# A change to a kernel

A Trainium2 kernel in raw Bass. Each change is traced through the code before it is run; then its result is given, and at the end why.

## The inputs

From the reference program:

~~~python
D_MODEL = 1024
BATCH = 1
SEQ = 4096
DEPTH = 1
DEC_BATCH = 8
DEC_SEQ = 16
PAST_LEN = 1024
CHUNK = 64
SSD_WIDTH = D_MODEL // 2
SSD_HEAD_DIM = 64
SSD_HEADS = SSD_WIDTH // SSD_HEAD_DIM
SSD_GROUPS = 2
SSD_HEADS_PER_GROUP = SSD_HEADS // SSD_GROUPS
SSD_STATE = 128
CONV_WIDTH = 4
CONV_DIM = SSD_WIDTH + 2 * SSD_GROUPS * SSD_STATE
GMLP_WIDTH = D_MODEL - SSD_WIDTH
GMLP_GROUPS = 8
GMLP_GROUP_DIM = GMLP_WIDTH // GMLP_GROUPS
GMLP_CHUNK = 128
IN_PROJ = SSD_WIDTH + CONV_DIM + SSD_HEADS + 2 * GMLP_WIDTH
N_EXPERT_GROUPS = 4
EXPERTS_PER_GROUP = 8
N_EXPERTS = N_EXPERT_GROUPS * EXPERTS_PER_GROUP
TOP_K_IN_GROUP = 2
D_EXPERT = 256
MOE_BLOCK = 128
EPS = 1e-6
kernel_name = "hybrid_ssd_gmlp_hmoe_stream_step"
~~~

The reference program's inputs, by name, type and shape:

~~~text
x_prompt: float32 [1, 4096, 1024]
x_sample: float32 [8, 16, 1024]
cache_conv: float32 [1, 8, 3, 1024]
state_ssm: float32 [1, 8, 8, 64, 128]
norm1_g: float32 [1, 1024]
w_in: float32 [1, 1024, 2568]
conv_w: float32 [1, 4, 1024]
conv_b: float32 [1, 1024]
dt_bias: float32 [1, 8]
a_log: float32 [1, 8]
d_skip: float32 [1, 8]
ssm_norm_g: float32 [1, 512]
ln_v_g: float32 [1, 512]
ln_v_b: float32 [1, 512]
w_spatial: float32 [1, 8, 128, 128]
b_spatial: float32 [1, 8, 128]
w_out: float32 [1, 1024, 1024]
norm2_g: float32 [1, 1024]
w_router_group: float32 [1, 1024, 4]
b_router_group: float32 [1, 4]
w_router_expert: float32 [1, 1024, 32]
b_router_expert: float32 [1, 32]
w_gate: float32 [1, 32, 1024, 256]
w_up: float32 [1, 32, 1024, 256]
w_down: float32 [1, 32, 256, 1024]
final_norm_g: float32 [1024]
~~~

## The kernel

This version passes the check below. Parts that the changes do not touch are left out, as marked.

~~~python
from contextlib import ExitStack
import concourse.bass as bass
from concourse import mybir
F32 = mybir.dt.float32
I32 = mybir.dt.int32
U32 = mybir.dt.uint32
ALU = mybir.AluOpType
ACT = mybir.ActivationFunctionType
AX = mybir.AxisListType
P = 128
D = 1024
KD = D // P
SEQ = 4096
NP = SEQ // P
NT = NP + 1
T = NT * P
SB, SL = 8, 16
H, HD = 8, 64
G, N = 2, 128
W = H * HD
CD = W + 2 * G * N
CB = CD // P
CW = 4
INP = W + CD + H + 2 * W
COL_Z, COL_X, COL_DT, COL_GU, COL_GV = 0, W, W + CD, W + CD + H, W + CD + H + W
NG, EG = 4, 8
NE = NG * EG
DE = 256
NR = NG + NE
R_G1, R_CBIAS, R_CW = 0, KD, KD + CB
R_BSP = R_CW + CW * CB
R_SG = R_BSP + H
R_BSS = R_SG + W // P
NROW = R_BSS + H
N_ROWS = 6
N_CONST = 3 + 2 + 3 + 2 + 1
W_GROUPS = ((COL_X, 512), (COL_X + 512, 512 + H), (COL_GU, 512), (COL_GV, 512), (COL_Z, 512))
NINIT = NE * T // P // 8
NBLK = 2 * T // P + NE
EPS = 1e-6
ARTANH = (2.000000007681758, 0.6666632164140268, 0.40024595229739224, 0.27965157758356346, 0.28157778304302755)
BIG = 1e30
class Steps:
    def __init__(self, eng, sem, fence=lambda n, k: None):
        self.eng, self.sem, self.base, self.n, self.fence = eng, sem, 0, 0, fence
    def inc(self, ins):
        self.n += 1
        ins.then_inc(self.sem, 1)
    def wait(self):
        self.eng.wait_ge(self.sem, self.base + self.n)
        self.fence(self.base, 0)
    def link(self, ins):
        self.inc(ins)
        self.wait()
    def loop_begin(self, per_turn):
        self.before, self.per_turn = self.base + self.n, per_turn
    def loop_at(self, turn):
        self.base, self.n = turn * self.per_turn + self.before, 0
    def loop_end(self, turns):
        assert self.n == self.per_turn, (self.n, self.per_turn)
        self.base, self.n = self.before + turns * self.per_turn, 0
def after(eng, sem, n):
    if isinstance(n, int) and n <= 0:
        return
    eng.wait_ge(sem, n)
DVE_TURN, POOL_TURN = 100, 32
GB = 4
WSLOTS = 4
def build(nc, x_prompt, x_sample, cache_conv, state_ssm, norm1_g, w_in, conv_w, conv_b, dt_bias, a_log,
# ... lines 70 to 73 left out
    with ctx:
        def sb(name, shape, dt=F32):
            return ctx.enter_context(nc.sbuf_tensor(name, shape, dt))
        def ps(name, shape):
            return ctx.enter_context(nc.psum_tensor(name, shape, F32))
        def sem(name):
            return ctx.enter_context(nc.semaphore(name))
        x2_d = nc.dram_tensor("x2_rows", [T + P, D], F32).ap()
        h2_d = nc.dram_tensor("h2_rows", [T + P, D], F32).ap()
        slot_d = nc.dram_tensor("slot_tokens", [NE * T + P, 2], F32).ap()
        W_IN = KD * INP
        ARENA = W_IN + KD * D
        arena = sb("arena", [P, ARENA])
# ... lines 87 to 97 left out
        neg_half = sb("neg_half", [P, 2])
        tok_id = sb("tok_id", [P, 1])
        g2_b = sb("g2_b", [P, D])
        lng_b = sb("lng_b", [P, W])
        lnb_b = sb("lnb_b", [P, W])
# ... lines 103 to 111 left out
        x_res = [sb(f"x_res{u}", [P, D]) for u in range(2)]
        hT = [sb(f"hT{u}", [P, KD, P]) for u in range(2)]
        xbc = sb("xbc", [P, CD])
        xT = sb("xT", [P, CB, P + CW - 1])
# ... lines 116 to 118 left out
        gu = [sb("gu", [P, W])] * 2
# ... lines 120 to 130 left out
        h2 = sb("h2", [P, D])
# ... lines 132 to 142 left out
        sq = sb("sq", [P, 4])
        rs = sb("rs", [P, 8])
# ... lines 145 to 154 left out
        slots_f = slots[:, :].bitcast(F32)
        spare = sb("spare", [P, 4])
# ... lines 157 to 161 left out
        tok_i = sb("tok_i", [P, P], I32)
        wt = sb("wt", [P, P])
        hb2 = [gv[:, 0:DE], gv[:, DE:2 * DE]]
        PB = [ps(f"PB{u}", [P, 512]) for u in range(2)]
        TB = [ps(f"TB{u}", [P, 4, P]) for u in range(2)]
        SS = ps("SS", [P, 2, 512])
        YB = ps("YB", [P, 512])
        MB = ps("MB", [P, 512])
# ... lines 170 to 174 left out
        names = """consts w_scaled eout_a cols_full cols_out ws_full ws_out
# ... lines 176 to 184 left out
            smp_zero smp_cache_T smp_cache_out smp_ws_T smp_ws_out smp_st_T smp_st_out smp_masks smp_dec_full
            smp_dec_out smp_new stateT_full stateT_out
            tab_cols tab_rows rows_ready lists_T lists_out tables gx_T gx_out0 gx_out1 gu_full silu_out hb_ready hbT_full hbT_out
            dn_full dn_out0 dn_out1 fin_sq fin_r fin_out""".split()
        s = {n: sem(n) for n in names}
        x_loaded = [sem(f"x_loaded{u}") for u in range(2)]
        res_loaded = [sem(f"res_loaded{u}") for u in range(2)]
# ... lines 192 to 194 left out
        x2_stored, h2_stored = sem("x2_stored"), sem("h2_stored")
        convp_stored, convs_stored, ssm_stored = (sem(n) for n in ("convp_stored", "convs_stored", "ssm_stored"))
        smp_loaded = sem("smp_loaded")
        w_loaded, wd_loaded = sem("w_loaded"), sem("wd_loaded")
        lists_loaded = sem("lists_loaded")
        gathered = [sem(f"gathered{n}") for n in range(GB)]
        added = sem("added")
        fx_loaded = [sem(f"fx_loaded{r}") for r in range(4)]
        fy_stored = [sem(f"fy_stored{u}") for u in range(2)]
        gf_loaded, pool_fin, slots_set = (sem(n) for n in ("gf_loaded", "pool_fin", "slots_set"))
        dve_step, pool_step = sem("dve_step"), sem("pool_step")
        x_tiles = x_prompt.rearrange("a (t p) d -> (a t) p d", p=P)
        y_tiles = y_prompt.rearrange("a (t p) d -> (a t) p d", p=P)
        x2_tiles = x2_d.rearrange("(t p) d -> t p d", p=P)
        h2_tiles = h2_d.rearrange("(t p) d -> t p d", p=P)
        def at_tile(tiles, t):
            if isinstance(t, int):
                return tiles[t, :, :]
            return tiles[bass.ds(t, 1), :, :].rearrange("a p d -> (a p) d")
        def input_tile(t):
            if isinstance(t, int) and t == NP:
                return x_sample.rearrange("b l d -> (b l) d")
            return at_tile(x_tiles, t)
        used = [0]
        def take(n):
            used[0] += n
            assert used[0] <= ARENA, used[0]
            return arena[:, used[0] - n:used[0]]
        CMW = SB * (P + SL)
# ... lines 224 to 234 left out
        used[0] = 0
        WSLOT = KD * 2 * DE + 2 * D
        SLOT_AT = [(k + WSLOTS - 1) % WSLOTS * WSLOT for k in range(WSLOTS)]
        SLOT = [arena[:, a:a + WSLOT] for a in SLOT_AT]
        assert sample_end <= SLOT_AT[0], sample_end
        FB = 4
        x_row = [take(D) for _ in range(FB)]
        used[0] = WSLOTS * WSLOT
        gf_b = take(D)
        fin_o = [take(D) for _ in range(2)]
        fin_s = take(D)
        def half(b):
            return slice(4 * b, 4 * b + 4)
        def flat(ap):
            return ap.rearrange("p a b -> p (a b)")
        class Turn:
# ... lines 251 to 257 left out
        def over_tiles(eng, turn, steps=None, per_turn=0):
# ... lines 259 to 279 left out
        def block_of(t):
            return lambda c: t[:, c * P:(c + 1) * P]
# ... lines 282 to 404 left out
        def pe_sample_setup(pe):
            pe.wait_ge(smp_loaded, 16 * (SB + 2))
            pe.wait_ge(s["state_ready"], NP + 1)
            R = SB * (CW - 1)
# ... lines 409 to 546 left out
        def act_x2sq(act, i, j, u):
            act.wait_ge(s["x2_half"], 2 * (i + 1))
            after(act, h2_stored, 16 * i)
            after(act, s["h2T_full"], 2 * i)
            nc.scalar.activation(h2[:, :], x_res[u][:, :], ACT.Square, accum_out=sq[:, 1:2]).then_inc(s["x2sq_ready"], 1)
        def act_xsq(act, j, u):
            act.wait_ge(x_loaded[u], 16 * (j + 1))
            nc.scalar.activation(flat(hT[u][:, :, :]), x_in[u][:, :], ACT.Square, accum_out=sq[:, 0:1]).then_inc(s["xsq_ready"], 1)
        def act_xT(act, t, u):
            for b in range(2):
                act.wait_ge(s["xT_full"], 2 * t + 1 + b)
                nc.scalar.activation(hT[u][:, half(b), :], TB[b][:, :, :], ACT.Copy).then_inc(s["xT_out"], 1)
        def act_h2T(act, i):
            for b in range(2):
                act.wait_ge(s["h2T_full"], 2 * i - 1 + b)
                nc.scalar.activation(tT[:, half(b), :], TB[b][:, :, :], ACT.Copy).then_inc(s["h2T_out"], 1)
        def act_sample_setup(act):
            R = SB * (CW - 1)
# ... lines 565 to 580 left out
        def act_phase1(act):
            for u in range(2):
                if u == 1:
                    act.wait_ge(s["xr_ready"], 1)
                act_xsq(act, 0, u)
                act_xT(act, u, u)
            act.wait_ge(s["proj0"], 1)
            nc.scalar.activation(xbc[:, 0:512], PB[0][:, :], ACT.Copy).then_inc(s["xbc0_out"], 1)
            act.wait_ge(s["proj1"], 1)
            nc.scalar.activation(xbc[:, 512:], PB[1][:, :], ACT.Copy).then_inc(s["xbc1_out"], 1)
            act.wait_ge(s["proj_gu"], 1)
            nc.scalar.activation(gu[0][:, :], PB[0][:, :], ACT.Gelu_apprx_tanh).then_inc(s["gu_out"], 1)
            act.wait_ge(s["proj_gv"], 1)
            nc.scalar.activation(gv[:, :], PB[1][:, :], ACT.Gelu_apprx_tanh).then_inc(s["gv_out"], 1)
            act.wait_ge(const_loaded, 16 * N_CONST)
            nc.scalar.activation(aneg_b[:, :], alog_b, ACT.Exp).then_inc(s["eout_a"], 1)
            act.wait_ge(s["dtneg_ready"], 1)
            nc.scalar.activation(dtw[:, 2, :], dtw[:, 1, :], ACT.Exp).then_inc(s["dtexp_ready"], 1)
            act.wait_ge(s["proj_z"], 1)
            nc.scalar.activation(zz[0][:, :], PB[1][:, :], ACT.Copy).then_inc(s["z_out"], 1)
            over_tiles(act, lambda tn: act_turn(act, tn))
        V = nc.vector
        def per_head(ap):
            return ap.rearrange("p (h a) -> p h a", a=1).broadcast_to([P, H, HD])
        def heads(ap):
            return ap.rearrange("p (h d) -> p h d", h=H)
# ... lines 607 to 706 left out
        def over(mask, n):
            return mask[:, :].rearrange("p (a t) -> p a t", a=1).broadcast_to([P, n, P])
        def dve_scale_x(dve, t, u):
            dve.wait_ge(s["xr_ready"], t + 1)
            V.tensor_scalar(x_in[u][:, :], x_in[u][:, :], rs[:, 0:1], None, ALU.mult).then_inc(s["x_scaled"], 1)
# ... lines 712 to 753 left out
        def dve_slots(dve, st, i):
# ... lines 755 to 769 left out
            st.link(V.scalar_tensor_tensor(out=rt[:, 1:2], in0=k2, scalar=float(T), in1=p2, op0=ALU.mult, op1=ALU.add))
            after(dve, scattered, 32 * (i - 1))
            st.inc(V.tensor_scalar(slots[:, 0:2], rt[:, 0:2], float(NE * T), None, ALU.add))
            for k, weight in enumerate((w1, w2)):
                st.inc(V.tensor_copy(slots_f[:, 2 + 2 * k:3 + 2 * k], tok_id[:, :]))
                st.inc(V.tensor_copy(slots_f[:, 3 + 2 * k:4 + 2 * k], weight))
            st.wait()
            V.tensor_scalar(tok_id[:, :], tok_id[:, :], float(P), None, ALU.add).then_inc(s["slots_ready"], 1)
            dve.wait_ge(s["slots_ready"], i)
        def dve_sample_masks(dve, st):
# ... lines 780 to 800 left out
        def dve_phase1(dve):
            st = Steps(dve, dve_step)
            V.memset(xT[:, :, 0:CW - 1], 0.0).then_inc(s["halo_saved"], 1)
            st.inc(V.memset(carry[:, :], 0.0))
            V.memset(state[:, :], 0.0).then_inc(s["state_ready"], 1)
            dve_scale_x(dve, 0, 0)
            dve_scale_x(dve, 1, 1)
            dve.wait_ge(s["cols_full"], 1)
            V.tensor_copy(cols[:, :], MB[:, 0:NROW]).then_inc(s["cols_out"], 1)
            dve.wait_ge(s["consts"], 1)
            st.link(V.tensor_scalar(place_i, place_i, P - 1, None, ALU.bitwise_and))
            V.tensor_scalar(slot_init[:, :, 0], place_i, float(T), None, ALU.add).then_inc(slots_set, 1)
            dve.wait_ge(s["cols_out"], 1)
            for g, (c, n) in enumerate(W_GROUPS):
                dve.wait_ge(win_loaded[g], 16)
                for k in range(KD):
                    ins = V.tensor_scalar(w_in_sb[:, k, c:c + n], w_in_sb[:, k, c:c + n], cols[:, R_G1 + k:R_G1 + k + 1], None, ALU.mult)
                ins.then_inc(s["w_scaled"], 1)
            dve.wait_ge(s["eout_a"], 1)
            st.link(V.tensor_scalar(aneg_b[:, :], aneg_b[:, :], -1.0, None, ALU.mult))
            dve_dt(dve, st, 0)
            dve_v(dve, st, 0)
            dve.wait_ge(s["ws_full"], 1)
            for b in range(2):
                V.tensor_tensor(wsT[:, half(b), :], SS[:, b, :].rearrange("p (h t) -> p h t", h=4), over(tri, 4),
                                ALU.mult).then_inc(s["ws_out"], 1)
            dve.wait_ge(wout_loaded, 16)
            for k in range(W // P):
                ins = V.tensor_scalar(w_out_sb[:, k, :], w_out_sb[:, k, :], cols[:, R_SG + k:R_SG + k + 1], None, ALU.mult)
            ins.then_inc(s["w_scaled"], 1)
            over_tiles(dve, lambda tn: dve_turn(dve, st, tn), st, DVE_TURN)
            return st
        def fence(n, k):
            if not isinstance(n, int):
                nc.gpsimd.tensor_tensor(spare[:, k:k + 1], neg_half[:, 0:1], neg_half[:, 0:1], ALU.mult)
        def root(pool, st, out, in_, scale, n):
            st.link(nc.gpsimd.tensor_scalar(out, in_, scale, EPS, ALU.mult, ALU.add))
            return nc.gpsimd.tensor_tensor(out, out, neg_half[:, 0:n], ALU.pow)
# ... lines 839 to 864 left out
        def pool_v(pool, st, t):
            pool.wait_ge(s["bn_ready"], t + 1)
            fence(t, 1)
            root(pool, st, rs[:, 4:5], mv[:, 1:2], 1.0, 1).then_inc(s["vr_ready"], 1)
# ... lines 869 to 896 left out
        def pool_phase1(pool):
            g = nc.gpsimd
            st = Steps(pool, pool_step, fence)
            def select(out, in_, op, fill, base, pattern, mult):
                st.link(g.affine_select(out=out, in_=in_, compare_op=op, fill=fill, base=base, pattern=pattern,
                                        channel_multiplier=mult))
            st.inc(g.memset(neg_half[:], -0.5))
            st.inc(g.memset(ident[:], 0.0))
            st.inc(g.memset(ones[:], 1.0))
            st.inc(g.memset(row_s[:], 1.0))
            st.link(g.memset(slot_init[:], 0))
            select(ident[:], ident[:], ALU.not_equal, 1.0, 0, [[-1, P]], 1)
            select(tri[:], ones[:], ALU.is_ge, 0.0, 0, [[1, P]], -1)
            select(stri[:], ones[:], ALU.is_gt, 0.0, 0, [[1, P]], -1)
            q_of = blk_s[:].rearrange("p (q l) -> p q l", q=SB)
            select(row_s[:], row_s[:], ALU.is_ge, 0.0, 0, [[-SL, SB]], 1)
            select(row_s[:], row_s[:], ALU.is_ge, 0.0, SL - 1, [[SL, SB]], -1)
            select(q_of, ones[:].rearrange("p (q l) -> p q l", q=SB), ALU.is_ge, 0.0, 0, [[-SL, SB], [0, SL]], 1)
            select(q_of, q_of, ALU.is_ge, 0.0, SL - 1, [[SL, SB], [0, SL]], -1)
            st.link(g.tensor_tensor(tri_s[:], tri[:], blk_s[:], ALU.mult))
            st.inc(g.iota(iota_i[:, 0:NG], pattern=[[1, NG]], base=-NG, channel_multiplier=0))
            st.inc(g.iota(iota_i[:, NG:NR], pattern=[[1, NE]], base=-NE, channel_multiplier=0))
            st.inc(g.iota(place_i, pattern=[[1, NINIT]], base=0, channel_multiplier=NINIT % P))
            st.link(g.iota(iota_i[:, NR:NR + 1], pattern=[[1, 1]], base=0, channel_multiplier=1))
            st.inc(g.tensor_copy(iota_g[:], iota_i[:, 0:NG]))
            st.inc(g.tensor_copy(iota_e[:], iota_i[:, NG:NR]))
            st.inc(g.tensor_copy(tok0[:], iota_i[:, NR:NR + 1]))
            g.tensor_copy(tok_id[:], iota_i[:, NR:NR + 1]).then_inc(s["consts"], 1)
            for t in range(2):
                pool.wait_ge(s["xsq_ready"], t + 1)
                if t == 1:
                    pool.wait_ge(s["x_scaled"], 1)
                root(pool, st, rs[:, 0:1], sq[:, 0:1], 1.0 / D, 1).then_inc(s["xr_ready"], 1)
            pool_dt(pool, st, 0)
            pool_v(pool, st, 0)
            over_tiles(pool, lambda tn: pool_turn(pool, st, tn), st, POOL_TURN)
            return st
        def sp_turn(sp, tn):
# ... lines 935 to 939 left out
            if tn.prev:
                sp.wait_ge(s["h2_ready"], i)
                sp.dma_start(at_tile(x2_tiles, i - 1), x_res[v][:, :]).then_inc(x2_stored, 16)
                sp.dma_start(at_tile(h2_tiles, i - 1), h2[:, :]).then_inc(h2_stored, 16)
            if tn.end:
                sp.dma_start(at_tile(x2_tiles, NT), x_res[v][:, :]).then_inc(x2_stored, 16)
                sp.dma_start(at_tile(h2_tiles, NT), h2[:, :]).then_inc(h2_stored, 16)
            if tn.next:
                after(sp, x2_stored, 16 * i)
                sp.dma_start(x_res[v][:, :], input_tile(i + 1)).then_inc(res_loaded[v], 16)
            if isinstance(i, int) and i == NP - 1:
                sp.wait_ge(s["xbc1_out"], NP)
                sp.dma_start(conv_prompt[0, 0, :, :], xbc[P - CW + 1:, :]).then_inc(convp_stored, 16)
                sp.wait_ge(s["dt_done"], NT)
                sp.dma_start(cache_sb[0:SB * (CW - 1), :], cache_conv.rearrange("a q l c -> (a q l) c")).then_inc(smp_loaded, 16)
# ... lines 955 to 965 left out
        def store_states(sp):
            sp.wait_ge(s["smp_new"], 8)
            sp.dma_start(ssm_sample.rearrange("a q (b h) d n -> (h d) (a q) b n", b=4), st_old).then_inc(ssm_stored, 16)
            sp.wait_ge(s["stateT_out"], 1)
            sp.dma_start(ssm_prompt.rearrange("a q (b h) d n -> (h d) (a q b) n", b=4),
                         tmp[:, :].rearrange("p (b n) -> p b n", b=4)).then_inc(ssm_stored, 16)
# ... lines 972 to 974 left out
            def small(dst, src, loaded=const_loaded):
                sp.dma_start(dst, src).then_inc(loaded, 16)
                count[loaded] += 1
# ... lines 978 to 1009 left out
        TAB_SLOT, TAB_NTH, TAB_EXPERT, TAB_PEND = 0, 1, 2, 3
        hTb = xdt[:, 0:2 * P].rearrange("p (k t) -> p k t", k=2)
        silu_g = [ycat[:, 0:DE], ycat[:, DE:2 * DE]]
        YBv = YB[:, 0:2 * P].rearrange("p (k t) -> p k t", k=2)
        list_rows = h2[:, 0:2 * P]
        g_buf = [x_in[0][:, :], x_in[1][:, :], flat(xc[:, :, :]), flat(dec[:, :, :])]
        y_buf = [x_res[0][:, :], x_res[1][:, :], flat(tT[:, :, :]), flat(wsT[:, :, :])]
        SURE = 2 * T // P // 2
        PAIRS = NBLK // 2
        def entry(eng, row, at, low, high):
            return eng.value_load(tab[0:1, row, at:at + 1], min_val=low, max_val=high)
        def pairs_used(eng):
            return eng.value_load(misc[0:1, 0:1], min_val=SURE, max_val=PAIRS)
        def over_pairs(eng, step):
            used = pairs_used(eng)
            for j in range(PAIRS):
                if j < SURE:
                    step(2 * j)
                    step(2 * j + 1)
                else:
                    with eng.If(j < used):
                        step(2 * j)
                        step(2 * j + 1)
            return used
        def dve_tables(dve, st):
# ... lines 1035 to 1077 left out
            dve.wait_ge(s["tab_rows"], 1)
            V.tensor_copy(tab[0:1, :, :], MB[0:1, :].rearrange("p (a b) -> p a b", a=4)).then_inc(s["tables"], 1)
            dve.wait_ge(s["lists_T"], 1)
            V.tensor_copy(tok_i[:, :], PB[1][:, 0:P]).then_inc(s["lists_out"], 1)
            V.tensor_copy(wt[:, :], PB[1][:, P:2 * P]).then_inc(s["lists_out"], 1)
        def load_row(sp, q, r):
            sp.dma_start(x_row[r], at_tile(x2_tiles, FB * q + r)).then_inc(fx_loaded[r], 16)
        def sp_phase2(sp):
            def of(x, e):
                return x[0, e, :, :] if isinstance(e, int) else x[0, bass.ds(e, 1), :, :].rearrange("a k n -> (a k) n")
            def load_gate_up(e, slot):
                gup = SLOT[slot][:, 0:KD * 2 * DE].rearrange("p (k n) -> p k n", k=KD)
                sp.dma_start(gup[:, :, 0:DE], of(w_gate, e).rearrange("(k p) n -> p k n", p=P)).then_inc(w_loaded, 16)
                sp.dma_start(gup[:, :, DE:], of(w_up, e).rearrange("(k p) n -> p k n", p=P)).then_inc(w_loaded, 16)
            def load_down(e, slot):
                dn = SLOT[slot][:, KD * 2 * DE:].rearrange("p (k n) -> p k n", k=2)
                sp.dma_start(dn, of(w_down, e).rearrange("(k p) n -> p k n", p=P)).then_inc(w_loaded, 16)
            sp.wait_ge(s["x2_half"], 2 * NT)
            load_gate_up(0, 0)
            load_down(0, 0)
            store_states(sp)
            sp.wait_ge(s["tables"], 1)
            sp.wait_ge(ssm_stored, 32)
            experts = sp.value_load(misc[0:1, 1:2], min_val=1, max_val=NE)
            for k in range(1, NE):
                with sp.If(k < experts):
                    expert = entry(sp, TAB_EXPERT, k, 0, NE - 1)
                    sp.wait_ge(w_loaded, 48 * k)
                    if k >= WSLOTS:
                        before = entry(sp, TAB_PEND, k - WSLOTS, 1, NBLK + 1)
                        sp.wait_ge(s["gu_full"], before)
                        load_gate_up(expert, k % WSLOTS)
                        sp.wait_ge(s["dn_full"], before)
                        load_down(expert, k % WSLOTS)
                    else:
                        load_gate_up(expert, k)
                        load_down(expert, k)
            sp.dma_start(gf_b, final_norm_g.rearrange("(a n) -> a n", a=1).broadcast_to([P, D])).then_inc(gf_loaded, 16)
        def pool_phase2(pool):
            pool.wait_ge(s["rows_ready"], 1)
            pool.wait_ge(scattered, 32 * NT)
            pool.wait_ge(h2_stored, 16 * (NT + 1))
            nc.gpsimd.indirect_dma_start(out=list_rows, out_offset=None, in_=slot_d.rearrange("(r n) a -> r (n a)", n=P),
                                         in_offset=bass.IndirectOffsetOnAxis(ap=row_i[:, 0:1], axis=0)).then_inc(lists_loaded, 16)
            pool.wait_ge(s["lists_out"], 2)
            pool.wait_ge(s["tables"], 1)
            def gather(b):
                n = b % GB
                after(pool, s["gx_T"], 2 * (b - GB + 1))
                nc.gpsimd.indirect_dma_start(out=g_buf[n], out_offset=None, in_=h2_d[:, :],
                                             in_offset=bass.IndirectOffsetOnAxis(ap=tok_i[:, b:b + 1], axis=0)).then_inc(gathered[n], 16)
            def step(b):
                gather(b + 3)
                after(pool, added, 16 * b)
                for k in range(2):
                    pool.wait_ge(s[f"dn_out{k}"], b + 1)
                nc.gpsimd.indirect_dma_start(out=x2_d[:, :], in_=y_buf[b % GB], in_offset=None, compute_op=ALU.add,
                                             out_offset=bass.IndirectOffsetOnAxis(ap=tok_i[:, b:b + 1], axis=0)).then_inc(added, 16)
                if b % 2 and b // 2 >= SURE - 1:
                    pool.wait_ge(gathered[(b + 3) % GB], 16 * ((b + 3) // GB + 1))
            for n in range(3):
                gather(n)
            return over_pairs(pool, step)
        def pe_rows(pe, b):
            pe.wait_ge(gathered[b % GB], 16 * (b // GB + 1))
            for k in range(2):
                after(pe, s[f"gx_out{k}"], b)
                for c in range(4):
                    mm = nc.tensor.transpose(TB[k][:, c, :], g_buf[b % GB][:, (4 * k + c) * P:(4 * k + c + 1) * P], ident[:])
                mm.then_inc(s["gx_T"], 1)
        def pe_gate_up(pe, b):
            u = b % 2
            slot = entry(pe, TAB_SLOT, b, 0, SLOT_AT[0])
            pe.wait_ge(w_loaded, entry(pe, TAB_NTH, b, 1, NE) * 48)
            for k in range(2):
                pe.wait_ge(s[f"gx_out{k}"], b + 1)
            after(pe, s["hb_ready"], b - 1)
            for k in range(KD):
                mm = nc.tensor.matmul(PB[u][:, :], hT[u][:, k, :], arena[:, bass.ds(slot + k * 2 * DE, 2 * DE)],
                                      start=k == 0, stop=k == KD - 1)
            mm.then_inc(s["gu_full"], 1)
# ... lines 1159 to 1168 left out
        def pe_phase2(pe):
# ... lines 1170 to 1175 left out
            def step(b):
                u = b % 2
                pe_gate_up(pe, b + 1)
                slot = entry(pe, TAB_SLOT, b, 0, SLOT_AT[0])
                pe.wait_ge(s["hb_ready"], b + 1)
                after(pe, s["hbT_out"], b)
                for k in range(2):
                    mm = nc.tensor.transpose(YBv[:, k, :], hb2[u][:, k * P:(k + 1) * P], ident[:])
                mm.then_inc(s["hbT_full"], 1)
                pe_rows(pe, b + 2)
                pe.wait_ge(s["hbT_out"], b + 1)
                for n in range(2):
                    after(pe, s[f"dn_out{n}"], b)
                    for k in range(2):
                        mm = nc.tensor.matmul(SS[:, n, :], hTb[:, k, :],
                                              arena[:, bass.ds(slot + KD * 2 * DE + k * D + n * 512, 512)],
                                              start=k == 0, stop=k == 1)
                mm.then_inc(s["dn_full"], 1)
            pe_rows(pe, 0)
            pe_rows(pe, 1)
            pe_gate_up(pe, 0)
            over_pairs(pe, step)
        def act_phase2(act):
            act.wait_ge(x2_stored, 16 * (NT + 1))
            act.wait_ge(s["lists_out"], 2)
            act.wait_ge(s["tables"], 1)
            def rows0(b):
                u = b % 2
                act.wait_ge(s["gx_T"], 2 * b + 1)
                after(act, s["gu_full"], b)
                nc.scalar.activation(hT[u][:, half(0), :], TB[0][:, :, :], ACT.Copy).then_inc(s["gx_out0"], 1)
            def silu(b):
                u = b % 2
                act.wait_ge(s["gu_full"], b + 2)
                after(act, s["hb_ready"], b - 1)
                nc.scalar.activation(silu_g[u], PB[u][:, 0:DE], ACT.Silu).then_inc(s["silu_out"], 1)
            def step(b):
                act.wait_ge(s["hbT_full"], b + 1)
                after(act, s["dn_full"], b + 1)
                nc.scalar.activation(hTb, YBv, ACT.Copy).then_inc(s["hbT_out"], 1)
                silu(b + 1)
                rows0(b + 2)
                act.wait_ge(s["dn_full"], b + 2)
                after(act, added, 16 * (b - GB + 1))
                nc.scalar.activation(y_buf[b % GB][:, 0:512], SS[:, 0, :], ACT.Copy, scale=wt[:, b:b + 1]).then_inc(s["dn_out0"], 1)
            rows0(0)
            rows0(1)
            silu(0)
            return over_pairs(act, step)
        def dve_phase2(dve, st):
            def rows1(b):
                u = b % 2
                dve.wait_ge(s["gx_T"], 2 * b + 2)
                after(dve, s["gu_full"], b)
                V.tensor_copy(hT[u][:, half(1), :], TB[1][:, :, :]).then_inc(s["gx_out1"], 1)
            def gate(b):
                u = b % 2
                dve.wait_ge(s["silu_out"], b + 1)
                after(dve, s["hbT_full"], b - 1)
                V.tensor_tensor(hb2[u], silu_g[u], PB[u][:, DE:], ALU.mult).then_inc(s["hb_ready"], 1)
            def step(b):
                gate(b + 1)
                rows1(b + 2)
                dve.wait_ge(s["dn_full"], b + 2)
                after(dve, added, 16 * (b - GB + 1))
                V.tensor_scalar(y_buf[b % GB][:, 512:], SS[:, 1, :], wt[:, b:b + 1], None, ALU.mult).then_inc(s["dn_out1"], 1)
            dve.wait_ge(x2_stored, 16 * (NT + 1))
            dve.wait_ge(convs_stored, 16 * CW)
            dve.wait_ge(s["tables"], 1)
            rows1(0)
            rows1(1)
            gate(0)
            return over_pairs(dve, step)
        LAST = NP // FB
        def over_out(eng, turn):
            for r in range(FB):
                turn(0, r)
            with eng.Fori(1, LAST - 1) as q:
                for r in range(FB):
                    turn(q, r)
            for t in range(NP - FB, NT):
                turn(t // FB, t % FB)
        def whole(eng, used):
            eng.wait_ge(s["gx_T"], 4 * used + 4)
            eng.wait_ge(s["dn_full"], 2 * used + 1)
        def sp_phase3(sp):
            used = pairs_used(sp)
            sp.wait_ge(added, 32 * used)
            whole(sp, used)
            for r in range(FB):
                load_row(sp, 0, r)
            def turn(q, r):
                t = FB * q + r
                sp.wait_ge(s["fin_out"], t + 1)
                known = isinstance(t, int)
                out = y_sample.rearrange("b l d -> (b l) d") if known and t == NP else at_tile(y_tiles, t)
                sp.dma_start(out, fin_o[r % 2]).then_inc(fy_stored[r % 2], 16)
                if not known or t + FB <= NP:
                    load_row(sp, q + 1, r)
            over_out(sp, turn)
            for u in range(2):
                sp.wait_ge(fy_stored[u], 16 * (NP // 2 + 1 - u))
            for sm, n in ((convp_stored, 1), (convs_stored, CW), (ssm_stored, 2), (x2_stored, NT + 1), (h2_stored, NT + 1)):
                sp.wait_ge(sm, 16 * n)
        def pool_phase3(pool, used):
            def turn(q, r):
                t = FB * q + r
                o = r % 2
                pool.wait_ge(s["fin_sq"], t + 1)
                after(pool, s["fin_out"], t - 1)
                fence(t, 2)
                nc.gpsimd.tensor_scalar(rs[:, o:o + 1], sq[:, o:o + 1], 1.0 / D, EPS, ALU.mult, ALU.add).then_inc(pool_fin, 1)
                pool.wait_ge(pool_fin, t + 1)
                nc.gpsimd.tensor_tensor(rs[:, o:o + 1], rs[:, o:o + 1], neg_half[:, 0:1], ALU.pow).then_inc(s["fin_r"], 1)
            fence(used, 3)
            over_out(pool, turn)
        def act_phase3(act, used):
            def turn(q, r):
                t = FB * q + r
                act.wait_ge(fx_loaded[r], 16 * (q + 1))
                after(act, s["fin_r"], t - 1)
                after(act, s["fin_sq"], t)
                nc.scalar.activation(fin_s, x_row[r], ACT.Square, accum_out=sq[:, r % 2:r % 2 + 1]).then_inc(s["fin_sq"], 1)
            over_out(act, turn)
        def dve_phase3(dve, used):
            def turn(q, r):
                t = FB * q + r
                o = r % 2
                dve.wait_ge(fx_loaded[r], 16 * (q + 1))
                dve.wait_ge(s["fin_r"], t + 1)
                after(dve, fy_stored[o], 16 * (2 * q + r // 2))
                V.scalar_tensor_tensor(out=fin_o[o], in0=x_row[r], scalar=rs[:, o:o + 1], in1=gf_b,
                                       op0=ALU.mult, op1=ALU.mult).then_inc(s["fin_out"], 1)
            dve.wait_ge(gf_loaded, 16)
            over_out(dve, turn)
        block = ctx.enter_context(nc.Block())
        @block.tensor
        def _(pe):
            pe_phase1(pe)
            pe_phase2(pe)
        @block.scalar
        def _(act):
            act_phase1(act)
            act_phase3(act, act_phase2(act))
        @block.vector
        def _(dve):
            st = dve_phase1(dve)
            dve_tables(dve, st)
            dve_phase3(dve, dve_phase2(dve, st))
        @block.gpsimd
        def _(pool):
            st = pool_phase1(pool)
            pool_phase3(pool, pool_phase2(pool))
        @block.sync
        def _(sp):
            sp_phase1(sp)
            sp_phase2(sp)
            sp_phase3(sp)
_INS = ["x_prompt", "x_sample", "cache_conv", "state_ssm", "norm1_g", "w_in", "conv_w", "conv_b", "dt_bias", "a_log",
        "d_skip", "ssm_norm_g", "ln_v_g", "ln_v_b", "w_spatial", "b_spatial", "w_out", "norm2_g",
        "w_router_group", "b_router_group", "w_router_expert", "b_router_expert", "w_gate", "w_up", "w_down",
        "final_norm_g"]
_OUTS = [(1, SEQ, D), (SB, SL, D), (1, 1, CW - 1, CD), (1, 1, H, HD, N), (1, SB, CW - 1, CD), (1, SB, H, HD, N),
         (1, SB, SL, W)]
def kernel(**inputs):
# ... lines 1341 to 1345 left out
    for name in _INS:
        a = _np.ascontiguousarray(inputs[name])
        arrays[f"in_{name}"] = a
        args.append(nc.dram_tensor(f"in_{name}", a.shape, mybir.dt.from_np(a.dtype), kind="ExternalInput").ap())
    for i, shape in enumerate(_OUTS):
        args.append(nc.dram_tensor(f"out_{i}", shape, F32, kind="ExternalOutput").ap())
# ... lines 1352 to 1355 left out
~~~

## The check

Each version is built for the chip and then run in the instruction-level simulator with its race detector on. The run must end, and the outputs must be finite and agree with the reference within bounds. A version can fail by a data race, a semaphore race, a deadlock, NaN or inf, wrong values, a read of memory that it has not written, or a refusal by the build. The simulator fills memory that was never written with NaN and refuses most reads of bytes that still belong to an earlier tile. The race detector takes semaphore waits and drains, with what follows from them, as order. Queue order serves between TensorE's matmuls and transposes, except in the row-tile case below; on another engine it does not order a compute instruction's write after an earlier compute instruction's read, whatever the distance. It also counts as data races, when nothing orders them, two engines on one PSUM bank and 32-partition quadrant, reads included; two matmuls from different row tiles of one tiling mode into one bank and quadrant; and two Pool instructions in which different Q7 cores both read or both write the same 16 partitions, the cores being counted from each operand's start partition. A wait on an engine's compute instruction covers its earlier compute instructions. Most reads of SBUF or PSUM bytes last written under another tensor's name are refused, padding included.

## Change 1, to the kernel above

~~~diff
--- before.py
+++ after.py
@@ -63,7 +63,8 @@
     if isinstance(n, int) and n <= 0:
         return
     eng.wait_ge(sem, n)
-DVE_TURN, POOL_TURN = 100, 32
+LATER = 8192
+DVE_TURN, POOL_TURN = 104, 32
 GB = 4
 WSLOTS = 4
 def build(nc, x_prompt, x_sample, cache_conv, state_ssm, norm1_g, w_in, conv_w, conv_b, dt_bias, a_log,
@@ -78,8 +79,9 @@
             return ctx.enter_context(nc.psum_tensor(name, shape, F32))
         def sem(name):
             return ctx.enter_context(nc.semaphore(name))
-        x2_d = nc.dram_tensor("x2_rows", [T + P, D], F32).ap()
+        x2_d = nc.dram_tensor("x2_rows", [T, D], F32).ap()
         h2_d = nc.dram_tensor("h2_rows", [T + P, D], F32).ap()
+        first_d = nc.dram_tensor("first_rows", [T, D], F32).ap()
         slot_d = nc.dram_tensor("slot_tokens", [NE * T + P, 2], F32).ap()
         W_IN = KD * INP
         ARENA = W_IN + KD * D
@@ -185,7 +187,7 @@
             smp_zero smp_cache_T smp_cache_out smp_ws_T smp_ws_out smp_st_T smp_st_out smp_masks smp_dec_full
             smp_dec_out smp_new stateT_full stateT_out
             tab_cols tab_rows rows_ready lists_T lists_out tables gx_T gx_out0 gx_out1 gu_full silu_out hb_ready hbT_full hbT_out
-            dn_full dn_out0 dn_out1 fin_sq fin_r fin_out""".split()
+            dn_full dn_out0 dn_out1 idx_out x2_added first_added fin_mean fin_sq fin_r fin_out""".split()
         s = {n: sem(n) for n in names}
         x_loaded = [sem(f"x_loaded{u}") for u in range(2)]
         res_loaded = [sem(f"res_loaded{u}") for u in range(2)]
@@ -198,10 +200,8 @@
         w_loaded, wd_loaded = sem("w_loaded"), sem("wd_loaded")
         lists_loaded = sem("lists_loaded")
         gathered = [sem(f"gathered{n}") for n in range(GB)]
-        added = sem("added")
-        fx_loaded = [sem(f"fx_loaded{r}") for r in range(4)]
-        fy_stored = [sem(f"fy_stored{u}") for u in range(2)]
-        gf_loaded, pool_fin, slots_set = (sem(n) for n in ("gf_loaded", "pool_fin", "slots_set"))
+        first_kept, first_back, x2_back, y_stored = (sem(n) for n in ("first_kept", "first_back", "x2_back", "y_stored"))
+        gf_loaded, slots_set = (sem(n) for n in ("gf_loaded", "slots_set"))
         dve_step, pool_step = sem("dve_step"), sem("pool_step")
         x_tiles = x_prompt.rearrange("a (t p) d -> (a t) p d", p=P)
         y_tiles = y_prompt.rearrange("a (t p) d -> (a t) p d", p=P)
@@ -216,6 +216,8 @@
                 return x_sample.rearrange("b l d -> (b l) d")
             return at_tile(x_tiles, t)
         used = [0]
+        def flat_of(ap):
+            return ap.rearrange("p a b -> p (a b)")
         def take(n):
             used[0] += n
             assert used[0] <= ARENA, used[0]
@@ -237,12 +239,11 @@
         SLOT_AT = [(k + WSLOTS - 1) % WSLOTS * WSLOT for k in range(WSLOTS)]
         SLOT = [arena[:, a:a + WSLOT] for a in SLOT_AT]
         assert sample_end <= SLOT_AT[0], sample_end
-        FB = 4
-        x_row = [take(D) for _ in range(FB)]
         used[0] = WSLOTS * WSLOT
         gf_b = take(D)
-        fin_o = [take(D) for _ in range(2)]
-        fin_s = take(D)
+        f_buf = [take(D) for _ in range(2)]
+        m_buf = [take(D), xbc[:, :]]
+        xr_buf = [flat_of(xT[:, :, :])[:, 0:D], g2_b[:, :]]
         def half(b):
             return slice(4 * b, 4 * b + 4)
         def flat(ap):
@@ -770,9 +771,12 @@
             st.link(V.scalar_tensor_tensor(out=rt[:, 1:2], in0=k2, scalar=float(T), in1=p2, op0=ALU.mult, op1=ALU.add))
             after(dve, scattered, 32 * (i - 1))
             st.inc(V.tensor_scalar(slots[:, 0:2], rt[:, 0:2], float(NE * T), None, ALU.add))
-            for k, weight in enumerate((w1, w2)):
-                st.inc(V.tensor_copy(slots_f[:, 2 + 2 * k:3 + 2 * k], tok_id[:, :]))
+            for k, (mine, other, weight) in enumerate(((k1, k2, w1), (k2, k1, w2))):
+                st.inc(V.tensor_scalar(slots_f[:, 2 + 2 * k:3 + 2 * k], mine, other, float(LATER), ALU.is_gt, ALU.mult))
                 st.inc(V.tensor_copy(slots_f[:, 3 + 2 * k:4 + 2 * k], weight))
+            st.wait()
+            for k in range(2):
+                st.inc(V.tensor_tensor(slots_f[:, 2 + 2 * k:3 + 2 * k], slots_f[:, 2 + 2 * k:3 + 2 * k], tok_id[:, :], ALU.add))
             st.wait()
             V.tensor_scalar(tok_id[:, :], tok_id[:, :], float(P), None, ALU.add).then_inc(s["slots_ready"], 1)
             dve.wait_ge(s["slots_ready"], i)
@@ -942,7 +946,6 @@
                 sp.dma_start(at_tile(x2_tiles, i - 1), x_res[v][:, :]).then_inc(x2_stored, 16)
                 sp.dma_start(at_tile(h2_tiles, i - 1), h2[:, :]).then_inc(h2_stored, 16)
             if tn.end:
-                sp.dma_start(at_tile(x2_tiles, NT), x_res[v][:, :]).then_inc(x2_stored, 16)
                 sp.dma_start(at_tile(h2_tiles, NT), h2[:, :]).then_inc(h2_stored, 16)
             if tn.next:
                 after(sp, x2_stored, 16 * i)
@@ -1014,6 +1017,7 @@
         list_rows = h2[:, 0:2 * P]
         g_buf = [x_in[0][:, :], x_in[1][:, :], flat(xc[:, :, :]), flat(dec[:, :, :])]
         y_buf = [x_res[0][:, :], x_res[1][:, :], flat(tT[:, :, :]), flat(wsT[:, :, :])]
+        first_i, last_i, smp_i = (lng_b[:, k * P:(k + 1) * P].bitcast(I32) for k in range(3))
         SURE = 2 * T // P // 2
         PAIRS = NBLK // 2
         def entry(eng, row, at, low, high):
@@ -1078,10 +1082,17 @@
             dve.wait_ge(s["tab_rows"], 1)
             V.tensor_copy(tab[0:1, :, :], MB[0:1, :].rearrange("p (a b) -> p a b", a=4)).then_inc(s["tables"], 1)
             dve.wait_ge(s["lists_T"], 1)
-            V.tensor_copy(tok_i[:, :], PB[1][:, 0:P]).then_inc(s["lists_out"], 1)
+            st.link(V.tensor_copy(first_i, PB[1][:, 0:P]))
+            V.tensor_scalar(tok_i[:, :], first_i, LATER - 1, None, ALU.bitwise_and).then_inc(s["lists_out"], 1)
             V.tensor_copy(wt[:, :], PB[1][:, P:2 * P]).then_inc(s["lists_out"], 1)
-        def load_row(sp, q, r):
-            sp.dma_start(x_row[r], at_tile(x2_tiles, FB * q + r)).then_inc(fx_loaded[r], 16)
+            early, last_f = lnb_b[:, 0:P], lnb_b[:, P:2 * P]
+            st.link(V.tensor_copy(last_f, first_i))
+            st.link(V.tensor_scalar(early, last_f, float(LATER), 2.0 * LATER, ALU.is_lt, ALU.mult))
+            st.link(V.scalar_tensor_tensor(out=last_f, in0=last_f, scalar=float(-LATER), in1=early, op0=ALU.add, op1=ALU.add))
+            st.inc(V.tensor_copy(last_i, last_f))
+            st.link(V.tensor_scalar(early, last_f, float(SEQ), 2.0 * LATER, ALU.is_lt, ALU.mult))
+            st.link(V.scalar_tensor_tensor(out=last_f, in0=last_f, scalar=float(-SEQ), in1=early, op0=ALU.add, op1=ALU.add))
+            V.tensor_copy(smp_i, last_f).then_inc(s["idx_out"], 1)
         def sp_phase2(sp):
             def of(x, e):
                 return x[0, e, :, :] if isinstance(e, int) else x[0, bass.ds(e, 1), :, :].rearrange("a k n -> (a k) n")
@@ -1093,6 +1104,7 @@
                 dn = SLOT[slot][:, KD * 2 * DE:].rearrange("p (k n) -> p k n", k=2)
                 sp.dma_start(dn, of(w_down, e).rearrange("(k p) n -> p k n", p=P)).then_inc(w_loaded, 16)
             sp.wait_ge(s["x2_half"], 2 * NT)
+            sp.dma_start(gf_b, final_norm_g.rearrange("(a n) -> a n", a=1).broadcast_to([P, D])).then_inc(gf_loaded, 16)
             load_gate_up(0, 0)
             load_down(0, 0)
             store_states(sp)
@@ -1112,32 +1124,59 @@
                     else:
                         load_gate_up(expert, k)
                         load_down(expert, k)
-            sp.dma_start(gf_b, final_norm_g.rearrange("(a n) -> a n", a=1).broadcast_to([P, D])).then_inc(gf_loaded, 16)
         def pool_phase2(pool):
             pool.wait_ge(s["rows_ready"], 1)
             pool.wait_ge(scattered, 32 * NT)
-            pool.wait_ge(h2_stored, 16 * (NT + 1))
+            pool.wait_ge(h2_stored, 16 * NT)
             nc.gpsimd.indirect_dma_start(out=list_rows, out_offset=None, in_=slot_d.rearrange("(r n) a -> r (n a)", n=P),
                                          in_offset=bass.IndirectOffsetOnAxis(ap=row_i[:, 0:1], axis=0)).then_inc(lists_loaded, 16)
             pool.wait_ge(s["lists_out"], 2)
             pool.wait_ge(s["tables"], 1)
+            pool.wait_ge(h2_stored, 16 * (NT + 1))
+            def rows_of(dram, out, index, b, done, last=T - 1):
+                nc.gpsimd.indirect_dma_start(out=out, out_offset=None, in_=dram, bounds_check=last, oob_is_err=False,
+                                             in_offset=bass.IndirectOffsetOnAxis(ap=index[:, b:b + 1], axis=0)).then_inc(done, 16)
+            def rows_to(dram, src, index, b, done, last=T - 1):
+                nc.gpsimd.indirect_dma_start(out=dram, in_=src, in_offset=None, bounds_check=last, oob_is_err=False,
+                                             out_offset=bass.IndirectOffsetOnAxis(ap=index[:, b:b + 1], axis=0)).then_inc(done, 16)
             def gather(b):
                 n = b % GB
                 after(pool, s["gx_T"], 2 * (b - GB + 1))
-                nc.gpsimd.indirect_dma_start(out=g_buf[n], out_offset=None, in_=h2_d[:, :],
-                                             in_offset=bass.IndirectOffsetOnAxis(ap=tok_i[:, b:b + 1], axis=0)).then_inc(gathered[n], 16)
+                rows_of(h2_d[:, :], g_buf[n], tok_i, b, gathered[n], T + P - 1)
+            def residual(b):
+                after(pool, s["x2_added"], b - 1)
+                rows_of(x2_d[:, :], xr_buf[b % 2], last_i, b, x2_back)
+            def earlier(b):
+                after(pool, first_kept, 16 * b)
+                after(pool, s["fin_sq"], b - 1)
+                rows_of(first_d[:, :], m_buf[b % 2], last_i, b, first_back)
             def step(b):
-                gather(b + 3)
-                after(pool, added, 16 * b)
                 for k in range(2):
                     pool.wait_ge(s[f"dn_out{k}"], b + 1)
-                nc.gpsimd.indirect_dma_start(out=x2_d[:, :], in_=y_buf[b % GB], in_offset=None, compute_op=ALU.add,
-                                             out_offset=bass.IndirectOffsetOnAxis(ap=tok_i[:, b:b + 1], axis=0)).then_inc(added, 16)
+                rows_to(first_d[:, :], y_buf[b % GB], first_i, b, first_kept)
+                gather(b + 3)
+                residual(b + 1)
+                pool.wait_ge(s["fin_sq"], b + 1)
+                r = rs[:, b % 2:b % 2 + 1]
+                nc.gpsimd.tensor_scalar(r, sq[:, b % 2:b % 2 + 1], 1.0 / D, EPS, ALU.mult, ALU.add).then_inc(s["fin_mean"], 1)
+                pool.wait_ge(s["fin_mean"], b + 1)
+                nc.gpsimd.tensor_tensor(r, r, neg_half[:, 0:1], ALU.pow).then_inc(s["fin_r"], 1)
+                earlier(b + 1)
+                pool.wait_ge(s["fin_out"], b + 1)
+                rows_to(y_prompt.rearrange("a n d -> (a n) d"), f_buf[b % 2], last_i, b, y_stored, SEQ - 1)
+                rows_to(y_sample.rearrange("a n d -> (a n) d"), f_buf[b % 2], smp_i, b, y_stored, P - 1)
                 if b % 2 and b // 2 >= SURE - 1:
                     pool.wait_ge(gathered[(b + 3) % GB], 16 * ((b + 3) // GB + 1))
+                    pool.wait_ge(x2_back, 16 * (b + 2))
+                    pool.wait_ge(first_back, 16 * (b + 2))
             for n in range(3):
                 gather(n)
-            return over_pairs(pool, step)
+            pool.wait_ge(s["idx_out"], 1)
+            pool.wait_ge(x2_stored, 16 * NT)
+            pool.wait_ge(convs_stored, 16 * CW)
+            residual(0)
+            earlier(0)
+            over_pairs(pool, step)
         def pe_rows(pe, b):
             pe.wait_ge(gathered[b % GB], 16 * (b // GB + 1))
             for k in range(2):
@@ -1196,7 +1235,7 @@
             pe_gate_up(pe, 0)
             over_pairs(pe, step)
         def act_phase2(act):
-            act.wait_ge(x2_stored, 16 * (NT + 1))
+            act.wait_ge(x2_stored, 16 * NT)
             act.wait_ge(s["lists_out"], 2)
             act.wait_ge(s["tables"], 1)
             def rows0(b):
@@ -1216,12 +1255,15 @@
                 silu(b + 1)
                 rows0(b + 2)
                 act.wait_ge(s["dn_full"], b + 2)
-                after(act, added, 16 * (b - GB + 1))
+                after(act, first_kept, 16 * (b - GB + 1))
+                after(act, s["x2_added"], b - GB + 1)
                 nc.scalar.activation(y_buf[b % GB][:, 0:512], SS[:, 0, :], ACT.Copy, scale=wt[:, b:b + 1]).then_inc(s["dn_out0"], 1)
+                act.wait_ge(s["first_added"], b + 1)
+                nc.scalar.activation(m_buf[b % 2], f_buf[b % 2], ACT.Square, accum_out=sq[:, b % 2:b % 2 + 1]).then_inc(s["fin_sq"], 1)
             rows0(0)
             rows0(1)
             silu(0)
-            return over_pairs(act, step)
+            over_pairs(act, step)
         def dve_phase2(dve, st):
             def rows1(b):
                 u = b % 2
@@ -1237,77 +1279,35 @@
                 gate(b + 1)
                 rows1(b + 2)
                 dve.wait_ge(s["dn_full"], b + 2)
-                after(dve, added, 16 * (b - GB + 1))
+                after(dve, first_kept, 16 * (b - GB + 1))
                 V.tensor_scalar(y_buf[b % GB][:, 512:], SS[:, 1, :], wt[:, b:b + 1], None, ALU.mult).then_inc(s["dn_out1"], 1)
-            dve.wait_ge(x2_stored, 16 * (NT + 1))
+                f = f_buf[b % 2]
+                for k in range(2):
+                    dve.wait_ge(s[f"dn_out{k}"], b + 1)
+                dve.wait_ge(x2_back, 16 * (b + 1))
+                after(dve, y_stored, 32 * (b - 1))
+                V.tensor_tensor(f, y_buf[b % GB], xr_buf[b % 2], ALU.add).then_inc(s["x2_added"], 1)
+                dve.wait_ge(s["x2_added"], b + 1)
+                dve.wait_ge(first_back, 16 * (b + 1))
+                V.tensor_tensor(f, f, m_buf[b % 2], ALU.add).then_inc(s["first_added"], 1)
+                dve.wait_ge(s["fin_r"], b + 1)
+                V.scalar_tensor_tensor(out=f, in0=f, scalar=rs[:, b % 2:b % 2 + 1], in1=gf_b, op0=ALU.mult,
+                                       op1=ALU.mult).then_inc(s["fin_out"], 1)
+            dve.wait_ge(x2_stored, 16 * NT)
             dve.wait_ge(convs_stored, 16 * CW)
             dve.wait_ge(s["tables"], 1)
             rows1(0)
             rows1(1)
             gate(0)
-            return over_pairs(dve, step)
-        LAST = NP // FB
-        def over_out(eng, turn):
-            for r in range(FB):
-                turn(0, r)
-            with eng.Fori(1, LAST - 1) as q:
-                for r in range(FB):
-                    turn(q, r)
-            for t in range(NP - FB, NT):
-                turn(t // FB, t % FB)
-        def whole(eng, used):
-            eng.wait_ge(s["gx_T"], 4 * used + 4)
-            eng.wait_ge(s["dn_full"], 2 * used + 1)
-        def sp_phase3(sp):
+            dve.wait_ge(gf_loaded, 16)
+            over_pairs(dve, step)
+        def sp_end(sp):
             used = pairs_used(sp)
-            sp.wait_ge(added, 32 * used)
-            whole(sp, used)
-            for r in range(FB):
-                load_row(sp, 0, r)
-            def turn(q, r):
-                t = FB * q + r
-                sp.wait_ge(s["fin_out"], t + 1)
-                known = isinstance(t, int)
-                out = y_sample.rearrange("b l d -> (b l) d") if known and t == NP else at_tile(y_tiles, t)
-                sp.dma_start(out, fin_o[r % 2]).then_inc(fy_stored[r % 2], 16)
-                if not known or t + FB <= NP:
-                    load_row(sp, q + 1, r)
-            over_out(sp, turn)
-            for u in range(2):
-                sp.wait_ge(fy_stored[u], 16 * (NP // 2 + 1 - u))
-            for sm, n in ((convp_stored, 1), (convs_stored, CW), (ssm_stored, 2), (x2_stored, NT + 1), (h2_stored, NT + 1)):
+            sp.wait_ge(y_stored, 64 * used)
+            sp.wait_ge(s["gx_T"], 4 * used + 4)
+            sp.wait_ge(s["gu_full"], 2 * used + 2)
+            for sm, n in ((convp_stored, 1), (convs_stored, CW), (ssm_stored, 2), (x2_stored, NT), (h2_stored, NT + 1)):
                 sp.wait_ge(sm, 16 * n)
-        def pool_phase3(pool, used):
-            def turn(q, r):
-                t = FB * q + r
-                o = r % 2
-                pool.wait_ge(s["fin_sq"], t + 1)
-                after(pool, s["fin_out"], t - 1)
-                fence(t, 2)
-                nc.gpsimd.tensor_scalar(rs[:, o:o + 1], sq[:, o:o + 1], 1.0 / D, EPS, ALU.mult, ALU.add).then_inc(pool_fin, 1)
-                pool.wait_ge(pool_fin, t + 1)
-                nc.gpsimd.tensor_tensor(rs[:, o:o + 1], rs[:, o:o + 1], neg_half[:, 0:1], ALU.pow).then_inc(s["fin_r"], 1)
-            fence(used, 3)
-            over_out(pool, turn)
-        def act_phase3(act, used):
-            def turn(q, r):
-                t = FB * q + r
-                act.wait_ge(fx_loaded[r], 16 * (q + 1))
-                after(act, s["fin_r"], t - 1)
-                after(act, s["fin_sq"], t)
-                nc.scalar.activation(fin_s, x_row[r], ACT.Square, accum_out=sq[:, r % 2:r % 2 + 1]).then_inc(s["fin_sq"], 1)
-            over_out(act, turn)
-        def dve_phase3(dve, used):
-            def turn(q, r):
-                t = FB * q + r
-                o = r % 2
-                dve.wait_ge(fx_loaded[r], 16 * (q + 1))
-                dve.wait_ge(s["fin_r"], t + 1)
-                after(dve, fy_stored[o], 16 * (2 * q + r // 2))
-                V.scalar_tensor_tensor(out=fin_o[o], in0=x_row[r], scalar=rs[:, o:o + 1], in1=gf_b,
-                                       op0=ALU.mult, op1=ALU.mult).then_inc(s["fin_out"], 1)
-            dve.wait_ge(gf_loaded, 16)
-            over_out(dve, turn)
         block = ctx.enter_context(nc.Block())
         @block.tensor
         def _(pe):
@@ -1316,21 +1316,21 @@
         @block.scalar
         def _(act):
             act_phase1(act)
-            act_phase3(act, act_phase2(act))
+            act_phase2(act)
         @block.vector
         def _(dve):
             st = dve_phase1(dve)
             dve_tables(dve, st)
-            dve_phase3(dve, dve_phase2(dve, st))
+            dve_phase2(dve, st)
         @block.gpsimd
         def _(pool):
-            st = pool_phase1(pool)
-            pool_phase3(pool, pool_phase2(pool))
+            pool_phase1(pool)
+            pool_phase2(pool)
         @block.sync
         def _(sp):
             sp_phase1(sp)
             sp_phase2(sp)
-            sp_phase3(sp)
+            sp_end(sp)
 _INS = ["x_prompt", "x_sample", "cache_conv", "state_ssm", "norm1_g", "w_in", "conv_w", "conv_b", "dt_bias", "a_log",
         "d_skip", "ssm_norm_g", "ln_v_g", "ln_v_b", "w_spatial", "b_spatial", "w_out", "norm2_g",
         "w_router_group", "b_router_group", "w_router_expert", "b_router_expert", "w_gate", "w_up", "w_down",
~~~

### Trace

1. The diff, hunk by hunk:
 - `LATER = 8192`; `DVE_TURN` 100 to 104.
 - `x2_d` shrinks to T rows; `first_d` is new DRAM of T rows.
 - Semaphores `added`, `fx_loaded`, `fy_stored`, `pool_fin` go. `first_kept`, `first_back`, `x2_back`, `y_stored`, `idx_out`, `x2_added`, `first_added`, `fin_mean` come.
 - `f_buf`, `m_buf` and `xr_buf` use arena, `xbc`, `xT` and `g2_b`.
 - `dve_slots` adds LATER to the token of the higher expert.
 - `sp_turn` drops the pad store of x2 and keeps that of h2.
 - `dve_tables` builds `first_i`, `last_i` and `smp_i` in `lng_b` through `lnb_b`.
 - `sp_phase2` loads `gf_b` early.
 - `pool_phase2` lists rows after `h2_stored >= 16 * NT` and moves the `NT + 1` wait later. It adds bounded gathers and scatters, and the final norm.
 - ACT and DVE steps gain the norm; phase 3 goes, `sp_end` arrives.

2. Step count. Formerly one slot increment plus 2*2 = 5; now 1 + 4 + 2 = 7. That is +2 per call. The constant rose by 4, which fits two tiles per loop turn; buffers do alternate over `u`. `over_tiles` is left out, so the count is only consistent, not proved.

3. Arena. W_IN = 8*2568 = 20544, ARENA = 28736 elements. Slots end at 4*6144 = 24576; `gf_b` to 25600, `f_buf` to 27648, `m_buf[0]` to 28672. It fits by 64 elements. `gf_b` now lands after `x2_half` reaches 2*NT, the same wait that already guards the first expert's weight loads.

4. Indices. A first use of token t has `first_i = t`; `last_i = t - 8192 + 16384 = t + 8192`, above T-1 = 4223, so skipped. A later use has `first_i = t + 8192`, skipped, and `last_i = t`. Padding 4224 to 4351 is skipped in both. `smp_i` for last 4096 to 4223 gives 0 to 127; for last 10 it gives 12298, skipped. `tok_i` masks with 8191 and keeps 4351. The arithmetic closes, and each value is exact in fp32.

5. DVE index chain. `early` and `last_f` are rewritten only after a `st.link` that covers earlier readers. `last_i` is copied before the second link on `early`. That closes it.

6. Cross-engine work for b = 0. DVE writes f, then `x2_added` 1, adds m, `first_added` 1; ACT squares, `fin_sq` 1; Pool computes, `fin_r` 1; DVE scales, `fin_out` 1; Pool stores. `earlier(1)` needs `first_kept` 16, issued earlier in the same Pool step. PE needs block 2's gather, issued before the loop. No cycle appears for b = 1 or a middle trip either.

7. The moved wait. Who still uses h2 when `list_rows = h2[:, 0:2 * P]` is written? At the end SP issues, back to back, `sp.dma_start(at_tile(h2_tiles, i - 1), h2[:, :])` and then `sp.dma_start(at_tile(h2_tiles, NT), h2[:, :])`, both incrementing `h2_stored` by 16. NT = 33, so the totals are 528 and then 544. Pool now waits `16 * NT` = 528 before the list gather; formerly 544. The pad store is still outstanding in the count. The Trainium skill, in "DMA: Bandwidth & Descriptors", states that a DMA's 16 increments come from engines finishing independently, and that two DMAs in flight on one semaphore let a wait pass on the later one's increments. Here 528 can be reached with, say, 12 from tile 32's store and 4 from the pad store. So different increments can meet this wait.

8. Is anything else ordering the two? `scattered` and `rows_ready` concern other work. The printed SP lines put no wait between the stores. Worse, the gather writes columns 0 to 255 of h2 while the pad store may still be reading them. The 544 wait comes only after the gather has been issued. So a data race stands behind the semaphore race.

9. `x2_back`. Pool issues `residual(0)` before the loop and `residual(1)` in step 0, behind `dn_out` 1 only, since `after(pool, s["x2_added"], 0)` is empty. DVE waits `x2_back >= 16` for block 0. Both gathers can be in flight, so increments of block 1 can meet that wait. At a middle b, `residual(b + 1)` waits for `x2_added` b, which covers block b-1 and not gather b. The same fault repeats in later steps.

10. `y_stored`. At b = 2 DVE waits 32, meaning block 0's two stores. Block 1's stores need `fin_out` 2, and that DVE step waited for no store. But before them Pool waits `first_kept` 32 in `earlier(2)`, for a scatter issued behind block 0's stores, so increments of blocks 0 and 1 do not mix. The replaced code had `fy_stored` per buffer.

11. `first_back` and `first_kept`. `earlier(b + 1)` follows `fin_sq` b+1, which implies gather b has landed. It also waits all prior `first_kept`, so at most one scatter is in flight. Both close.

12. Stale rows. A skipped row of `m_buf` keeps ACT's square from block b-2, since ACT writes squares there. Such a row iterates f to f² plus y and x2: from 1 this gives 2, 5, 26, 677, 4.6e5, 2e11, 4e22, then inf. It needs about eight skipped turns of one parity in one partition. Skips are over half of all slots, so it is plausible late in the run. Such rows are not stored, so outputs stay clean. What a skipped row leaves is not stated by the Trainium skill.

13. Ranking. Met first is the 528 wait on `h2_stored`, with two stores in flight. The overlapping h2 access follows directly, then `x2_back` at block 0; overflow in dead rows would come much later. The forecast is a semaphore race, with a data race on h2 as the nearest alternative.

Verdict before the run: it fails with a semaphore race (chance of passing: 5 in 100).

### Result

The version failed with a semaphore race.

~~~text
SemaphoreRace: Pool (I-21854) waits for semaphore $230 h2_stored >= 528, which can be met by SP (I-25003) (incremented it to 528) and also by SP (I-25004) (incremented it to 544): on hardware the wait may pass after either.
~~~

## Trying a fix

Step 7 found it: Pool's `h2_stored >= 528` can be met by SP's store to 528 or its pad store to 544. Pool must wait 544 before writing `list_rows`. Step 9 shows the slip on `x2_back`; step 12's squares need `h2`.

~~~diff
--- before.py
+++ after.py
@@ -1128,10 +1128,9 @@
             pool.wait_ge(s["rows_ready"], 1)
             pool.wait_ge(scattered, 32 * NT)
-            pool.wait_ge(h2_stored, 16 * NT)
+            pool.wait_ge(h2_stored, 16 * (NT + 1))
             nc.gpsimd.indirect_dma_start(out=list_rows, out_offset=None, in_=slot_d.rearrange("(r n) a -> r (n a)", n=P),
                                          in_offset=bass.IndirectOffsetOnAxis(ap=row_i[:, 0:1], axis=0)).then_inc(lists_loaded, 16)
             pool.wait_ge(s["lists_out"], 2)
             pool.wait_ge(s["tables"], 1)
-            pool.wait_ge(h2_stored, 16 * (NT + 1))
             def rows_of(dram, out, index, b, done, last=T - 1):
                 nc.gpsimd.indirect_dma_start(out=out, out_offset=None, in_=dram, bounds_check=last, oob_is_err=False,
@@ -1145,5 +1144,5 @@
                 rows_of(h2_d[:, :], g_buf[n], tok_i, b, gathered[n], T + P - 1)
             def residual(b):
-                after(pool, s["x2_added"], b - 1)
+                after(pool, s["x2_added"], b)
                 rows_of(x2_d[:, :], xr_buf[b % 2], last_i, b, x2_back)
             def earlier(b):
@@ -1164,4 +1163,5 @@
                 earlier(b + 1)
                 pool.wait_ge(s["fin_out"], b + 1)
+                after(pool, y_stored, 32 * b)
                 rows_to(y_prompt.rearrange("a n d -> (a n) d"), f_buf[b % 2], last_i, b, y_stored, SEQ - 1)
                 rows_to(y_sample.rearrange("a n d -> (a n) d"), f_buf[b % 2], smp_i, b, y_stored, P - 1)
@@ -1260,5 +1260,5 @@
                 nc.scalar.activation(y_buf[b % GB][:, 0:512], SS[:, 0, :], ACT.Copy, scale=wt[:, b:b + 1]).then_inc(s["dn_out0"], 1)
                 act.wait_ge(s["first_added"], b + 1)
-                nc.scalar.activation(m_buf[b % 2], f_buf[b % 2], ACT.Square, accum_out=sq[:, b % 2:b % 2 + 1]).then_inc(s["fin_sq"], 1)
+                nc.scalar.activation(h2[:, :], f_buf[b % 2], ACT.Square, accum_out=sq[:, b % 2:b % 2 + 1]).then_inc(s["fin_sq"], 1)
             rows0(0)
             rows0(1)
~~~

All of `h2_stored` lands before the list gather. Each residual gather follows the add that consumed the previous one, and each block's two stores follow all earlier stores, so increments cannot mix. The new waits close no cycle and add no semaphore. ACT writes `h2` only after `first_added`, behind Pool's 544 wait and `lists_out`. Left-out users of `xT` or `xbc`, and the bounded gathers over unwritten `first_d` rows, remain the main risks. Chance of passing: 72 in 100.

The patched version passed the check.

The run confirms that the full 544 wait cures the `h2_stored` race and that the patched order ends; it was not run on a chip. Delaying `residual(b + 1)` adds more order than separate semaphores per buffer would, and gives up that overlap. The 544 wait gives up the early list gather, which a separate semaphore for the pad store would not have made safe, since that store still reads the bytes of h2 that the gather writes. No hunk was tested alone. "step 12's squares need `h2`" overstates: no run showed the overflow or that `h2` is required.

## Why change 1 failed

The deciding rule comes from the Trainium skill's DMA page: two DMAs in flight on one semaphore can fill each other's counts, so a partial total does not name a finished DMA. Before the change Pool waited for `16 * (NT + 1)`, the full total, before gathering the lists.

A chip can be harmed: mixed increments may reach the partial count while tile 32's store still reads h2, so list bytes could reach real rows of `h2_d`.

The trace in hindsight. The forecast was right. Steps 7 and 8 decided it. Step 9 named a further fault that no run showed, because the check stopped first; the patched version does not have it. `residual(b + 1)` now waits for block b's add, and each block's two stores wait for all stores before them. The overflow of step 12 stays unsettled; the patched version removes its path by squaring into `h2[:, :]` instead of `m_buf`. That its run ended agrees with step 6 for the order as patched. Its pass also agrees with the count of step 2, though `over_tiles` stays left out.

To carry over. When a change lowers a wait on a DMA semaphore below its final total, check whether a later DMA on that semaphore can already be in flight, and which buffer the weaker wait was protecting.
